# HGRN chain: level products cut into 64x64 blocks, and the two heads of a pair stepped together

A Trainium2 kernel in Tile, reviewed for correctness before it was run.

## The reference

~~~python
import jax, jax.numpy as jnp
from jax import lax
import numpy as np
D_MODEL = 1024
BATCH = 1
SEQ = 512
DEPTH = 1
MEM_LEN = 256
MIX_WIDTH = D_MODEL
HGRN_WIDTH = MIX_WIDTH // 2
MLSTM_WIDTH = MIX_WIDTH - HGRN_WIDTH
HGRN_HEADS = 4
HGRN_HEAD_DIM = HGRN_WIDTH // HGRN_HEADS
MLSTM_HEADS = 4
MLSTM_HEAD_DIM = MLSTM_WIDTH // MLSTM_HEADS
CONV_WIDTH = 5
XATTN_HEADS = 4
XATTN_HEAD_DIM = D_MODEL // XATTN_HEADS
D_FF = 4 * D_MODEL
CHUNK = 64
NORM_EPS = 1e-6
MLSTM_FGATE_BIAS = 3.0
IN_SPLITS = (HGRN_WIDTH, HGRN_WIDTH, HGRN_WIDTH, HGRN_WIDTH, HGRN_WIDTH,
             MLSTM_WIDTH, MLSTM_WIDTH, MLSTM_WIDTH, MLSTM_WIDTH,
             MLSTM_HEADS, MLSTM_HEADS, MLSTM_HEADS, MLSTM_HEADS)
D_IN = 5 * HGRN_WIDTH + 4 * MLSTM_WIDTH + 4 * MLSTM_HEADS
kernel_name = "bidir_hgrn2_mlstm_hybrid_encoder"
def rmsnorm(x, g):
    x32 = x.astype(jnp.float32)
    y = x32 * lax.rsqrt(jnp.mean(x32 * x32, axis=-1, keepdims=True) + NORM_EPS)
    return (y * g.astype(jnp.float32)).astype(x.dtype)
def head_rmsnorm(h, g, n_heads):
    b, s, w = h.shape
    h32 = h.astype(jnp.float32).reshape(b, s, n_heads, w // n_heads)
    h32 = h32 * lax.rsqrt(jnp.mean(h32 * h32, axis=-1, keepdims=True) + NORM_EPS)
    return (h32.reshape(b, s, w) * g.astype(jnp.float32)).astype(h.dtype)
def split_cols(t, sizes):
    idx = np.cumsum(np.array(sizes))[:-1].tolist()
    return jnp.split(t, idx, axis=-1)
def to_heads(t, n_heads):
    b, s, w = t.shape
    return t.reshape(b, s, n_heads, w // n_heads).transpose(0, 2, 1, 3)
def from_heads(t):
    b, h, s, d = t.shape
    return t.transpose(0, 2, 1, 3).reshape(b, s, h * d)
def to_chunks(t):
    b, h, s = t.shape[:3]
    t = t.reshape(b, h, s // CHUNK, CHUNK, *t.shape[3:])
    return jnp.moveaxis(t, 2, 0)
def from_chunks(t):
    t = jnp.moveaxis(t, 0, 2)
    b, h, n, c = t.shape[:4]
    return t.reshape(b, h, n * c, *t.shape[4:])
def flip_seq(t):
    return jnp.flip(t, axis=2)
def hgrn2_scan(q, k, v, log_f):
    b, h, _, dk = q.shape
    dv = v.shape[-1]
    tril = jnp.tril(jnp.ones((CHUNK, CHUNK), dtype=bool))
    def step(state, xs):
        qc, kc, vc, lfc = xs
        cum = jnp.cumsum(lfc, axis=-2)
        o_inter = jnp.einsum('bhtd,bhde->bhte', qc * jnp.exp(cum), state)
        diff = cum[:, :, :, None, :] - cum[:, :, None, :, :]
        decay = jnp.exp(jnp.where(tril[:, :, None], diff, -jnp.inf))
        scores = jnp.einsum('bhtd,bhsd,bhtsd->bhts', qc, kc, decay)
        o_intra = jnp.einsum('bhts,bhse->bhte', scores, vc)
        cum_last = cum[:, :, -1:, :]
        k_dec = kc * jnp.exp(cum_last - cum)
        state = (jnp.exp(cum_last[:, :, 0, :])[..., None] * state
                 + jnp.einsum('bhsd,bhse->bhde', k_dec, vc))
        return state, o_inter + o_intra
    s0 = jnp.zeros((b, h, dk, dv), jnp.float32)
    xs = tuple(to_chunks(t.astype(jnp.float32)) for t in (q, k, v, log_f))
    _, o = lax.scan(step, s0, xs)
    return from_chunks(o)
def mlstm_scan(q, k, v, ig, log_fg):
    b, h, _, d = q.shape
    tril = jnp.tril(jnp.ones((CHUNK, CHUNK), dtype=bool))
    def step(carry, xs):
        c_st, n_st, m = carry
        qc, kc, vc, igc, lfc = xs
        cum = jnp.cumsum(lfc, axis=-1)
        log_d = cum[..., :, None] - cum[..., None, :] + igc[..., None, :]
        log_d = jnp.where(tril, log_d, -jnp.inf)
        log_inter = cum + m[..., None]
        m_t = jnp.maximum(jnp.max(log_d, axis=-1), log_inter)
        d_mat = jnp.exp(log_d - m_t[..., None])
        w_inter = jnp.exp(log_inter - m_t)
        scores = jnp.einsum('bhtd,bhsd->bhts', qc, kc) * d_mat
        num = (jnp.einsum('bhts,bhse->bhte', scores, vc)
               + w_inter[..., None] * jnp.einsum('bhtd,bhde->bhte', qc, c_st))
        den = jnp.sum(scores, axis=-1) + w_inter * jnp.einsum('bhtd,bhd->bht', qc, n_st)
        h_out = num / jnp.maximum(jnp.abs(den), jnp.exp(-m_t))[..., None]
        cum_last = cum[..., -1]
        log_w = cum_last[..., None] - cum + igc
        m_new = jnp.maximum(cum_last + m, jnp.max(log_w, axis=-1))
        carry_w = jnp.exp(cum_last + m - m_new)
        k_w = kc * jnp.exp(log_w - m_new[..., None])[..., None]
        c_st = carry_w[..., None, None] * c_st + jnp.einsum('bhsd,bhse->bhde', k_w, vc)
        n_st = carry_w[..., None] * n_st + jnp.sum(k_w, axis=-2)
        return (c_st, n_st, m_new), h_out
    init = (jnp.zeros((b, h, d, d), jnp.float32),
            jnp.zeros((b, h, d), jnp.float32),
            jnp.zeros((b, h), jnp.float32))
    xs = tuple(to_chunks(t.astype(jnp.float32)) for t in (q, k, v, ig, log_fg))
    _, hs = lax.scan(step, init, xs)
    return from_chunks(hs)
def layer_lower_bounds(logits):
    p = jax.nn.softmax(logits.astype(jnp.float32), axis=1)
    c = jnp.cumsum(p, axis=1)
    return c - c[:, :1]
def lower_bounded_log_forget(z, lb):
    z = z.astype(jnp.float32)
    return jnp.logaddexp(jnp.log(lb), jnp.log1p(-lb) + jax.nn.log_sigmoid(z))
def centred_dwconv(x, w, b):
    y = lax.conv_general_dilated(
        x, w[:, None, :], window_strides=(1,),
        padding=[(CONV_WIDTH // 2, CONV_WIDTH // 2)],
        dimension_numbers=('NWC', 'WIO', 'NWC'),
        feature_group_count=x.shape[-1])
    return y + b
def token_mixer(xn, w_in, b_in, lb_fwd, lb_bwd, conv_w, conv_b, hgrn_g, mlstm_g, w_out):
    proj = xn @ w_in + b_in
    (h_q, h_f_fwd, h_f_bwd, h_i, h_g,
     m_q, m_k, m_v, m_o,
     m_ig_fwd, m_ig_bwd, m_fg_fwd, m_fg_bwd) = split_cols(proj, IN_SPLITS)
    q_h = to_heads(jax.nn.silu(h_q), HGRN_HEADS)
    v_h = to_heads(h_i, HGRN_HEADS)
    lf_fwd = to_heads(lower_bounded_log_forget(h_f_fwd, lb_fwd), HGRN_HEADS)
    lf_bwd = to_heads(lower_bounded_log_forget(h_f_bwd, lb_bwd), HGRN_HEADS)
    k_fwd = -jnp.expm1(lf_fwd)
    k_bwd = -jnp.expm1(lf_bwd)
    o_h = (hgrn2_scan(q_h, k_fwd, v_h, lf_fwd)
           + flip_seq(hgrn2_scan(flip_seq(q_h), flip_seq(k_bwd), flip_seq(v_h), flip_seq(lf_bwd))))
    hgrn_out = head_rmsnorm(from_heads(o_h).astype(xn.dtype), hgrn_g, HGRN_HEADS) * jax.nn.silu(h_g)
    qk = jax.nn.silu(centred_dwconv(jnp.concatenate([m_q, m_k], axis=-1), conv_w, conv_b))
    m_q, m_k = jnp.split(qk, 2, axis=-1)
    q_m = to_heads(m_q, MLSTM_HEADS)
    k_m = to_heads(m_k, MLSTM_HEADS) * (MLSTM_HEAD_DIM ** -0.5)
    v_m = to_heads(m_v, MLSTM_HEADS)
    ig_fwd = jnp.swapaxes(m_ig_fwd, 1, 2).astype(jnp.float32)
    ig_bwd = jnp.swapaxes(m_ig_bwd, 1, 2).astype(jnp.float32)
    lfg_fwd = jax.nn.log_sigmoid(jnp.swapaxes(m_fg_fwd, 1, 2).astype(jnp.float32))
    lfg_bwd = jax.nn.log_sigmoid(jnp.swapaxes(m_fg_bwd, 1, 2).astype(jnp.float32))
    h_m = (mlstm_scan(q_m, k_m, v_m, ig_fwd, lfg_fwd)
           + flip_seq(mlstm_scan(flip_seq(q_m), flip_seq(k_m), flip_seq(v_m),
                                 flip_seq(ig_bwd), flip_seq(lfg_bwd))))
    mlstm_out = head_rmsnorm(from_heads(h_m).astype(xn.dtype), mlstm_g, MLSTM_HEADS) * jax.nn.sigmoid(m_o)
    return jnp.concatenate([hgrn_out, mlstm_out], axis=-1) @ w_out
def cross_attention(xn, memn, w_q, w_kv, w_o):
    b, s, _ = xn.shape
    q = (xn @ w_q).reshape(b, s, XATTN_HEADS, XATTN_HEAD_DIM)
    k, v = jnp.split(memn @ w_kv, 2, axis=-1)
    k = k.reshape(b, -1, XATTN_HEADS, XATTN_HEAD_DIM)
    v = v.reshape(b, -1, XATTN_HEADS, XATTN_HEAD_DIM)
    scores = jnp.einsum('bqhd,bkhd->bhqk', q, k).astype(jnp.float32) * (XATTN_HEAD_DIM ** -0.5)
    p = jax.nn.softmax(scores, axis=-1).astype(v.dtype)
    o = jnp.einsum('bhqk,bkhd->bqhd', p, v).reshape(b, s, D_MODEL)
    return o @ w_o
def squared_relu_mlp(xn, w_up, w_down):
    return jnp.square(jax.nn.relu(xn @ w_up)) @ w_down
def setup_inputs(seed: int = 0) -> dict:
    key = jax.random.key(seed)
    ks = jax.random.split(key, 20)
    def nrm(k, shape, scale):
        return jax.random.normal(k, shape, jnp.float32) * scale
    def gain(k, shape):
        return 1.0 + 0.05 * jax.random.normal(k, shape, jnp.float32)
    fgate_offset = jnp.concatenate([jnp.zeros((D_IN - 2 * MLSTM_HEADS,), jnp.float32),
                                    jnp.full((2 * MLSTM_HEADS,), MLSTM_FGATE_BIAS, jnp.float32)])
    return {
        "x": nrm(ks[0], (BATCH, SEQ, D_MODEL), 1.0),
        "mem": nrm(ks[1], (BATCH, MEM_LEN, D_MODEL), 1.0),
        "norm_mix": gain(ks[2], (DEPTH, D_MODEL)),
        "norm_xattn": gain(ks[3], (DEPTH, D_MODEL)),
        "norm_mem": gain(ks[4], (DEPTH, D_MODEL)),
        "norm_mlp": gain(ks[5], (DEPTH, D_MODEL)),
        "norm_final": gain(ks[6], (D_MODEL,)),
        "w_in": nrm(ks[7], (DEPTH, D_MODEL, D_IN), D_MODEL ** -0.5),
        "b_in": nrm(ks[8], (DEPTH, D_IN), 0.02) + fgate_offset,
        "hgrn_lb_logits": nrm(ks[9], (2, DEPTH, HGRN_WIDTH), 0.5),
        "hgrn_norm": gain(ks[10], (DEPTH, HGRN_WIDTH)),
        "mlstm_conv_w": nrm(ks[11], (DEPTH, CONV_WIDTH, 2 * MLSTM_WIDTH), CONV_WIDTH ** -0.5),
        "mlstm_conv_b": nrm(ks[12], (DEPTH, 2 * MLSTM_WIDTH), 0.02),
        "mlstm_norm": gain(ks[13], (DEPTH, MLSTM_WIDTH)),
        "w_out": nrm(ks[14], (DEPTH, MIX_WIDTH, D_MODEL), MIX_WIDTH ** -0.5),
        "w_xq": nrm(ks[15], (DEPTH, D_MODEL, D_MODEL), D_MODEL ** -0.5),
        "w_xkv": nrm(ks[16], (DEPTH, D_MODEL, 2 * D_MODEL), D_MODEL ** -0.5),
        "w_xo": nrm(ks[17], (DEPTH, D_MODEL, D_MODEL), D_MODEL ** -0.5),
        "w_up": nrm(ks[18], (DEPTH, D_MODEL, D_FF), D_MODEL ** -0.5),
        "w_down": nrm(ks[19], (DEPTH, D_FF, D_MODEL), D_FF ** -0.5),
    }
def reference(x, mem, norm_mix, norm_xattn, norm_mem, norm_mlp, norm_final, w_in, b_in,
              hgrn_lb_logits, hgrn_norm, mlstm_conv_w, mlstm_conv_b, mlstm_norm, w_out,
              w_xq, w_xkv, w_xo, w_up, w_down):
    lb = layer_lower_bounds(hgrn_lb_logits)
    for l in range(DEPTH):
        x = x + token_mixer(rmsnorm(x, norm_mix[l]), w_in[l], b_in[l], lb[0, l], lb[1, l],
                            mlstm_conv_w[l], mlstm_conv_b[l], hgrn_norm[l], mlstm_norm[l], w_out[l])
        x = x + cross_attention(rmsnorm(x, norm_xattn[l]), rmsnorm(mem, norm_mem[l]),
                                w_xq[l], w_xkv[l], w_xo[l])
        x = x + squared_relu_mlp(rmsnorm(x, norm_mlp[l]), w_up[l], w_down[l])
    return rmsnorm(x, norm_final)
_drawn_inputs = setup_inputs
def setup_inputs(seed=0):
    import zlib
    import numpy as np
    out = dict(_drawn_inputs(seed))
    spreads = {}
    factors = {'norm_xattn': 8.0,
     'norm_mem': 8.0,
     'hgrn_norm': 2.713,
     'mlstm_conv_b': 8.0,
     'mlstm_norm': 3.136,
     'norm_mlp': 6.197}
    for name, (base, spread) in spreads.items():
        noise = np.random.default_rng([zlib.crc32(name.encode()), seed]).standard_normal(out[name].shape)
        drawn = base * np.exp(spread * noise) if base else spread * noise
        out[name] = __import__('jax').numpy.asarray(drawn.astype(out[name].dtype))
    for name, factor in factors.items():
        out[name] = (out[name] * factor).astype(out[name].dtype)
    return out
~~~

## The kernel before

This version passed the check below.

Parts that the change does not touch are left out, as marked.

~~~python
from contextlib import ExitStack
from itertools import chain
import numpy as np
import concourse.bass as bass
import concourse.tile as tile
from concourse import mybir
from concourse._compat import with_exitstack
F32 = mybir.dt.float32
F32R = mybir.dt.float32r
U8 = mybir.dt.uint8
AF = mybir.ActivationFunctionType
ALU = mybir.AluOpType
AX = mybir.AxisListType
PSUM = bass.MemoryType.PSUM
P = 128
S = 512
D = 1024
M = 256
KT = D // P
NT = S // P
NH = 4
EPS = 1e-6
NEG = -1.0e30
KSCALE = float(128 ** -0.5)
XSCALE = float(256 ** -0.5)
V_XATTN, V_MEM, V_MLP = 0, 8, 16
V_Q, V_FF, V_FB, V_G = 24, 28, 32, 36
V_MQK, V_MO, V_GATE = 40, 48, 52
V_HN, V_MN = 53, 57
V_CW, V_CB, V_LB = 61, 101, 109
NV = 117
C_ID, C_MF, C_MB, C_SEL, NC1 = 0, 128, 256, 384, 392
C_INC, C_SUF, C_ISUF, C_PRE, C_ONE = 0, 128, 256, 384, 512
NC_ = NC1 + 640
LEVELS = (1, 2, 4, 8, 16, 32, 64)
def _split_order():
    def d(m, c0, n):
        return [("d", m, 0, c0 + P * i) for i in range(n)]
    def t(m, k0, c0, n=4):
        return [("t", m, k0 + 2 * i, c0) for i in range(n)]
    seq = t("in", 0, 1536) + [("d", "gate", 0, 0)]
    for g in (0, 512, 1024, 2048):
# ... lines 43 to 57 left out
    seq += [("t", "down", 8 * f + 2 * g, 512) for f in range(4) for g in range(2)]
    return seq
SEQ = _split_order()
SIDX = {key: i for i, key in enumerate(SEQ)}
NSTREAM = len(SEQ) - 8
@with_exitstack
def trunk(ctx: ExitStack, tc: tile.TileContext, x, mem, wpk, vec, cst, lmask, rmask, rows, out):
    nc = tc.nc
    big = ctx.enter_context(tc.tile_pool(name="big", bufs=1))
    sb = ctx.enter_context(tc.tile_pool(name="sb", bufs=1))
    psm = ctx.enter_context(tc.tile_pool(name="psm", bufs=4, space=PSUM))
    pss = ctx.enter_context(tc.tile_pool(name="pss", bufs=4, space=PSUM))
    v, sc, gp, pe = nc.vector, nc.scalar, nc.gpsimd, nc.tensor
    cnt = [0]
    def nm(s):
        cnt[0] += 1
        return f"{s}_{cnt[0]}"
    def T(tag, w, bufs, dt=F32):
        return (sb if w == 516 else big).tile([P, w], dt, tag=tag, name=nm(tag), bufs=bufs)
    def mmb():
        return psm.tile([P, 512], F32, tag="mm", name=nm("mm"))
    def smb():
        return pss.tile([P, 512], F32, tag="sm", name=nm("sm"))
    def tiny(w):
        return sb.tile([P, w], F32, tag=f"tiny{w}", name=nm("tiny"), bufs=2 if w == 8 else 6)
    def ap(t, off, *dims):
        a = t[:, :]
        return bass.AP(a.tensor, a.offset + off, [list(a.ap[0])] + [list(d) for d in dims])
    A16 = lambda: T("as", 2560, 2)
    A4 = lambda dt=F32: T("a4", 1024, 10, dt)
    T2 = lambda: T("t2", 516, 5)
    G4 = lambda dt=F32: T("gate", 1024, 2, dt)
    RG = lambda: T("rg", 1024, 1)
    VV = lambda: T("vv", 516, 8)
    XT = lambda: [T("xT", 4096, 2, F32R) for _ in range(2)]
    YT1 = lambda dt=F32R: T("yT", 1024, 8, dt)
    hl = lambda t: (t[:, 0:512], t[:, 512:1024])
    cs = sb.tile([P, NC1], F32, name="cs")
    vc = sb.tile([P, NV], F32, name="vc")
    lm = sb.tile([P, len(LEVELS) * P], U8, name="lm")
# ... lines 98 to 101 left out
    misc = sb.tile([P, 64], F32, name="misc")
    nh = misc[:, 0:1]
    nh0 = misc[:, 1:2]
    gp.memset(nh0, -0.5)
    sc.activation(nh, nh0, AF.Copy)
    def load_x(t):
        nc.sync.dma_start(out=xtile[t], in_=x[t * P:t * P + P, :])
# ... lines 109 to 114 left out
    for g in range(2):
        pe.matmul(gmix[g], lhsT=one1.to_broadcast([1, P]), rhs=grow1[0:1, g * 512:g * 512 + 512], start=True, stop=True)
    def small_setup():
        lmf = A4()
        nc.sync.dma_start(out=vc, in_=vec)
        nc.sync.dma_start(out=lmf[:, 0:len(LEVELS) * P], in_=lmask)
        v.tensor_copy(lm, lmf[:, 0:len(LEVELS) * P])
        le, lr = tiny(8), tiny(8)
        lg = vc[:, V_LB:V_LB + 8]
# ... lines 124 to 131 left out
    selr = sb.tile([P, 8], F32R, name="selr")
    lb = misc[:, 10:26]
    negb = misc[:, 2:10]
    def rstd_of(ss, w, n):
        ms = tiny(w)
        v.tensor_scalar(out=ms, in0=ss, scalar1=1.0 / n, scalar2=EPS, op0=ALU.mult, op1=ALU.add)
        r = tiny(w)
        gp.tensor_tensor(out=r, in0=ms, in1=nh.to_broadcast([P, w]), op=ALU.pow)
        return r, ms
    chains = []
    turn = [0]
    rate = [1]
# ... lines 144 to 146 left out
    def tick1():
        if chains:
            turn[0] += 1
            g = chains[turn[0] % min(2, len(chains))]
            try:
                next(g)
            except StopIteration:
                chains.remove(g)
    def drain():
        while chains:
            tick()
    st_tiles, hl_tiles = {}, {}
    def load(i):
        if i >= NSTREAM or i in st_tiles:
            return
        t = T("st", 1024, 3)
        nc.sync.dma_start(out=t, in_=wpk[i])
        st_tiles[i] = t
    def split(i):
        if i >= NSTREAM or i in hl_tiles:
            return
        load(i)
        s = st_tiles[i]
        hi, lo = T("wh", 1024, 3, F32R), T("wl", 1024, 3, F32R)
        if SEQ[i][1] == "in" and i > 4:
            sc.activation(lo, s, AF.Copy, scale=-1.0)
            gp.dma_start(out=lo, in_=wpk[i], accum_op=ALU.add)
            sc.activation(hi, s, AF.Copy)
        else:
            split_out(hi, lo, s)
        hl_tiles[i] = (hi, lo)
    def weights(key):
        i = SIDX[key]
        with (tc.high_priority() if i > 2 else ExitStack()):
            for n in range(i, i + 3):
                split(n)
            load(i + 3)
        return hl_tiles[i]
    def split_out(dst_hi, dst_lo, src):
        sc.activation(dst_hi, src, AF.Copy)
        v.tensor_tensor(out=dst_lo, in0=src, in1=dst_hi.bitcast(F32), op=ALU.subtract)
    def mm3(ps, ah, al, bh, bl, first, last):
        pe.matmul(ps, lhsT=ah, rhs=bh, start=first, stop=False)
        pe.matmul(ps, lhsT=ah, rhs=bl, start=False, stop=False)
        pe.matmul(ps, lhsT=al, rhs=bh, start=False, stop=last)
    def xk(tiles, n=512):
        o = []
        for k in range(8):
            t = tiles[k // 4]
            b = (k % 4) * 2 * n
            o.append((t[:, b:b + n], t[:, b + n:b + 2 * n]))
        return o
    def proj_d(mat, c0, xs, n=512, count=2):
        for j in range(count):
            wh, wl = weights(("d", mat, 0, c0 + P * j))
            ps = mmb()
            for k in range(8):
                z = slice(k * P, k * P + P)
                mm3(ps[:, :n], wh[:, z], wl[:, z], xs[k][0], xs[k][1], k == 0, k == 7)
                if k == 3:
                    tick()
            yield ps
            tick()
    def proj_t(mat, k0, c0, xs, ntile=4, pre=None, late=False):
        acc = [mmb() for _ in range(ntile)]
        def part(t, q, w):
            for k in range(2):
                kk = 2 * q + k
                xh, xl = xs[kk][0][:, t * P:t * P + P], xs[kk][1][:, t * P:t * P + P]
                z = slice(k * 512, k * 512 + 512)
                mm3(acc[t], xh, xl, w[0][:, z], w[1][:, z], kk == 0, kk == 7)
        for q in range(2 if late else 3):
            w = weights(("t", mat, k0 + 2 * q, c0))
            for t in range(ntile):
# ... lines 221 to 223 left out
        if pre is not None:
            pre()
        tail = [(q, weights(("t", mat, k0 + 2 * q, c0))) for q in range(2 if late else 3, 4)]
        for t in range(ntile):
            for q, w in tail:
                part(t, q, w)
            yield t, acc[t]
            if t % 2 == 1:
                tick()
# ... lines 233 to 239 left out
    for t in range(4):
# ... lines 241 to 244 left out
        with tc.high_priority():
            for g in range(2):
# ... lines 247 to 249 left out
                for k in range(4):
                    pe.transpose(ps[:, k * P:k * P + P], xg[:, k * P:k * P + P], ident)
                p3 = ps[:, :].rearrange("p (k t) -> p k t", t=P)
                split_out(ap(xT[g], t * P, [1024, 4], [1, P]), ap(xT[g], 512 + t * P, [1024, 4], [1, P]), p3)
        if t < 2:
            split(t)
    small_setup()
    xs = xk(xT)
    vh = []
    def bias_row(i):
        b = T2()
        nc.sync.dma_start(out=b[:, 0:512], in_=rows[1 + i // 2:2 + i // 2, (i % 2) * 512:(i % 2) * 512 + 512].to_broadcast([P, 512]))
        return b
    bvh = bias_row(0)
    for t, ps in proj_t("in", 0, 1536, xs):
        d = VV()
        v.tensor_tensor(out=d[:, 0:512], in0=ps, in1=bvh[:, 0:512], op=ALU.add)
        vh.append(d)
    ys = [None] * 8
    def hgrn_evac(p, which, psums, st):
        for j, ps in psums:
            h = 2 * p + j
            if which == 0:
                sg = T2()
                bq = vc[:, V_Q + h:V_Q + h + 1]
                sc.activation(sg[:, 0:512], ps, AF.Sigmoid, bias=bq)
                qt = T2()
                v.scalar_tensor_tensor(out=qt[:, 0:512], in0=ps, scalar=bq, in1=sg[:, 0:512], op0=ALU.add, op1=ALU.mult)
                st[h] = {"q": qt}
            else:
                dr = which - 1
                s_ = st[h]
                if dr == 0:
                    s_["f"], s_["k"] = A4(), A4()
                z = slice(dr * 512, dr * 512 + 512)
                c = dr * 4 + h
                sg = s_["f"][:, z]
                sc.activation(sg, ps, AF.Sigmoid, bias=vc[:, V_FF + c:V_FF + c + 1])
                kk = s_["k"][:, z]
                sc.activation(kk, ps, AF.Sigmoid, bias=negb[:, c:c + 1], scale=-1.0)
                oml, lbc = lb[:, 8 + c:9 + c], lb[:, c:c + 1]
                v.tensor_scalar(out=sg, in0=sg, scalar1=oml, scalar2=lbc, op0=ALU.mult, op1=ALU.add)
                v.tensor_scalar(out=kk, in0=kk, scalar1=oml, scalar2=None, op0=ALU.mult)
    def hgrn_chain(h, s_):
        q, f, k = s_["q"], s_["f"], s_["k"]
        q2 = A4()
        v.tensor_tensor(out=q2[:, 0:512], in0=q[:, 0:512], in1=f[:, 512:1024], op=ALU.mult)
        v.tensor_tensor(out=q2[:, 512:1024], in0=q[:, 0:512], in1=f[:, 0:512], op=ALU.mult)
        A = A16()
        Adiag = ap(A, 0, [512 + P, 4], [1, P])
        kc = T2()
        v.tensor_tensor(out=kc[:, 0:512], in0=k[:, 0:512], in1=k[:, 512:1024], op=ALU.add)
        yield
        ps = smb()
        for w in range(4):
            z = slice(w * P, w * P + P)
            pe.matmul(ps[:, z], lhsT=kc[:, z], rhs=q[:, z], start=True, stop=True)
        sc.activation(Adiag, ps[:, :].rearrange("p (w t) -> p w t", t=P), AF.Copy)
        def kcomb(L):
            t = T2()
            sc.activation(t[:, 0:512].rearrange("p (b e j) -> p b e j", e=2, j=L),
                          ap(k, 0, [2 * L, 512 // (2 * L)], [512 + L, 2], [1, L]), AF.Copy)
            return t
        kc = kcomb(1)
        yield
        for li, L in enumerate(LEVELS):
            ps = smb()
            for w in range(4):
                z = slice(w * P, w * P + P)
                pe.matmul(ps[:, z], lhsT=kc[:, z],
                          rhs=ap(q2, w * P, [2 * L, P // (2 * L)], [512 + L, 2], [1, L]), start=True, stop=True)
            update(q2, k, f, L)
            if L < 64:
                kc = kcomb(2 * L)
            v.copy_predicated(Adiag, lm[:, li * P:li * P + P].unsqueeze(1).to_broadcast([P, 4, P]),
                              ps[:, :].rearrange("p (w t) -> p w t", t=P))
            yield
        ps = smb()
        for b in range(2):
            w0, w1 = slice(b * 256, b * 256 + P), slice(b * 256 + P, b * 256 + 256)
            pe.matmul(ps[:, b * 256 + P:b * 256 + 256], lhsT=k[:, w0], rhs=q2[:, 512 + b * 256 + P:512 + b * 256 + 256], start=True, stop=True)
            pe.matmul(ps[:, b * 256:b * 256 + P], lhsT=k[:, 512 + b * 256 + P:512 + b * 256 + 256], rhs=q2[:, w0], start=True, stop=True)
        sc.activation(ap(A, P, [1024 + 256, 2], [1, P]), ap(ps, P, [256, 2], [1, P]), AF.Copy)
        sc.activation(ap(A, 512, [1024 + 256, 2], [1, P]), ap(ps, 0, [256, 2], [1, P]), AF.Copy)
        update(q2, k, f, 128)
        yield
        for dr in range(2):
            ps = smb()
            for i in range(2):
                if dr == 0:
                    pe.matmul(ps[:, i * 256:i * 256 + 256], lhsT=k[:, i * P:i * P + P], rhs=q2[:, 768:1024], start=True, stop=True)
                else:
                    pe.matmul(ps[:, i * 256:i * 256 + 256], lhsT=k[:, 768 + i * P:768 + i * P + P], rhs=q2[:, 0:256], start=True, stop=True)
            dst = ap(A, 256, [512, 2], [1, 256]) if dr == 0 else ap(A, 1024, [512, 2], [1, 256])
            sc.activation(dst, ps[:, :].rearrange("p (i t) -> p i t", t=256), AF.Copy)
        yield
        ps = smb()
        for t in range(4):
            for s in range(4):
                pe.matmul(ps[:, t * P:t * P + P], lhsT=A[:, s * 512 + t * P:s * 512 + t * P + P],
                          rhs=vh[s][:, h * P:h * P + P], start=(s == 0), stop=(s == 3))
        o = T2()
        sc.activation(o[:, 0:512], ps, AF.Copy)
        yield
        yield from head_out(o, s_["gate"], V_HN + h, h)
    def update(q2, k, f, L):
        nb = 512 // (2 * L)
        if L == 128:
            qa, ta = ap(q2, 0, [896, 2], [1, P]), ap(f, 640, [-384, 2], [0, P])
            v.tensor_tensor(out=qa, in0=qa, in1=ta, op=ALU.mult)
            ka, tb = ap(k, 0, [896, 2], [1, P]), ap(f, 128, [640, 2], [0, P])
            v.tensor_tensor(out=ka, in0=ka, in1=tb, op=ALU.mult)
            return
        qa = ap(q2, 0, [512 + L, 2], [2 * L, nb], [1, L])
        ta = ap(f, 512 + L, [-(512 + L), 2], [2 * L, nb], [0, L])
        v.tensor_tensor(out=qa, in0=qa, in1=ta, op=ALU.mult)
        ka = ap(k, 0, [512 + L, 2], [2 * L, nb], [1, L])
        tb = ap(f, L, [512 - L, 2], [2 * L, nb], [0, L])
        v.tensor_tensor(out=ka, in0=ka, in1=tb, op=ALU.mult)
        if L < 128:
            fa = ap(f, 0, [512, 2], [2 * L, nb])
            fb = ap(f, L, [512, 2], [2 * L, nb])
            v.tensor_tensor(out=fa, in0=fa, in1=fb, op=ALU.mult)
    def head_out(o, gate, gcol, idx):
        junk = T2()
        ss = tiny(4)
        for t in range(4):
            z = slice(t * P, t * P + P)
            sc.activation(junk[:, z], o[:, z], AF.Square, accum_out=ss[:, t:t + 1])
        r, _ = rstd_of(ss, 4, P)
        v.tensor_tensor(out=o[:, 0:512].rearrange("p (t e) -> p t e", e=P),
                        in0=o[:, 0:512].rearrange("p (t e) -> p t e", e=P),
                        in1=r.unsqueeze(2).to_broadcast([P, 4, P]), op=ALU.mult)
        yield
        ps = smb()
        for t in range(4):
            z = slice(t * P, t * P + P)
            pe.transpose(ps[:, z], o[:, z], ident)
        v.scalar_tensor_tensor(out=gate, in0=ps, scalar=vc[:, gcol:gcol + 1], in1=gate, op0=ALU.mult, op1=ALU.mult)
        ys[idx] = hl(YT1())
        split_out(ys[idx][0], ys[idx][1], gate)
        yield
    ml = {}
    def gates_proj():
        gh, gl = weights(("d", "gate", 0, 0))
        ps = mmb()
        for k in range(8):
            z = slice(k * P, k * P + P)
            mm3(ps, gh[:, z], gl[:, z], xs[k][0], xs[k][1], k == 0, k == 7)
        grow = A4()
        sc.activation(grow[:, 0:512], ps, AF.Identity, bias=vc[:, V_GATE:V_GATE + 1])
        ml["grow"] = grow
    def gates_chain():
        grow = ml["grow"]
        ps = smb()
        for t in range(4):
            pe.transpose(ps[:, t * P:t * P + P], grow[:, t * P:t * P + P], ident)
        gt = sb.tile([P, 64], F32, name="gt")
        v.tensor_copy(gt[:, :].rearrange("p (w g h) -> p w g h", g=4, h=4), ap(ps, 0, [P, 4], [32, 4], [1, 4]))
# ... lines 409 to 425 left out
        for _ in range(4):
            yield
        tri = A4()
        nc.sync.dma_start(out=tri[:, 0:640], in_=cst[:, NC1:NC_])
        pb = smb()
        for i, c in enumerate((C_INC, C_SUF, C_ISUF, C_PRE, C_ONE)):
            pe.matmul(pb[:, i * 32:i * 32 + 32], lhsT=tri[:, c:c + P], rhs=lf, start=True, stop=True)
        bd = sb.tile([P, 128], F32, name="bd")
        b4 = lambda g, w, dr: bd[:, g * 32 + w * 8 + dr * 4:g * 32 + w * 8 + dr * 4 + 4]
# ... lines 435 to 447 left out
        ml["bd"] = lambda g, w, dr, h: bd[:, g * 32 + w * 8 + dr * 4 + h:g * 32 + w * 8 + dr * 4 + h + 1]
        yield
        lp = A4()
        gp.memset(lp[:, 0:512], 0.0)
# ... lines 452 to 454 left out
        for t in range(4):
            pe.transpose(ps[:, t * P:t * P + P], lp[:, t * P:t * P + P], ident)
        lrow = grow[:, 512:1024]
        sc.activation(lrow[0:64, 0:512], ps[0:64, :], AF.Copy)
        rm = lp[:, 512:1024]
        nc.sync.dma_start(out=rm[0:64, 0:512], in_=rmask)
        yield
        fm = A4()
        Fr, mr = fm[:, 0:512], fm[:, 512:1024]
        gp.memset(Fr[0:64, 0:512], 0.0)
        gp.memset(mr[0:64, 0:512], 0.0)
        def rows_ap(t, dr):
            a = t[0:4, 0:512] if dr == 0 else t[32:36, 0:512]
            if dr == 0:
                return a
            return bass.AP(a.tensor, a.offset + 511, [list(a.ap[0]), [-1, 512]])
        for dr in range(2):
            v.tensor_tensor_scan(out=rows_ap(mr, dr), data0=rows_ap(lrow, dr), data1=rows_ap(grow, dr),
                                 initial=0.0, op0=ALU.add, op1=ALU.max)
            v.tensor_tensor_scan(out=rows_ap(Fr, dr), data0=rows_ap(rm, dr), data1=rows_ap(lrow, dr),
                                 initial=0.0, op0=ALU.mult, op1=ALU.add)
        yield
        v.tensor_tensor(out=Fr[0:64, 0:512], in0=Fr[0:64, 0:512], in1=mr[0:64, 0:512], op=ALU.subtract)
        ar = big.tile([64, 1024], F32R, name="ar")
# ... lines 479 to 481 left out
        for t in range(4):
            pe.transpose(ps[:, t * 64:t * 64 + 64], mr[0:64, t * P:t * P + P], ident[0:64, 0:64])
        em = sb.tile([P, 32], F32, name="em")
        sc.activation(em[:, :].rearrange("p (w g h) -> p w g h", g=2, h=4), ap(ps, 0, [64, 4], [32, 2], [1, 4]), AF.Exp, scale=-1.0)
        ml["em"] = em
        yield
    mv = []
    def mv_proj():
        b = bias_row(1)
        for t, ps in proj_t("in", 0, 3584, xs):
            d = VV()
            gp.memset(ap(d, P, [129, 4], [1, 1]), 1.0)
            v.tensor_tensor(out=ap(d, 0, [129, 4], [1, P]), in0=ps[:, :].rearrange("p (h e) -> p h e", e=P),
                            in1=b[:, 0:512].rearrange("p (h e) -> p h e", e=P), op=ALU.add)
            mv.append(d)
    mq = {}
    def conv_evac(h, isk, ps):
        c = (4 if isk else 0) + h
        pad = T2()
        gp.memset(pad[:, 0:2], 0.0)
# ... lines 502 to 511 left out
        if not isk:
            mq[h] = YT1(F32)
        v.scalar_tensor_tensor(out=mq[h][:, isk * 512:isk * 512 + 512], in0=a, scalar=KSCALE if isk else 1.0,
                               in1=sg, op0=ALU.mult, op1=ALU.mult)
    def mlstm_chain(h, gate):
# ... lines 517 to 519 left out
        for dr in range(2):
            pa = smb()
            lw = selr[0:64, dr * 4 + h:dr * 4 + h + 1].to_broadcast([64, P])
            pe.matmul(pa, lhsT=lw, rhs=ar[:, 0:512], start=True, stop=False)
            pe.matmul(pa, lhsT=lw, rhs=ar[:, 512:1024], start=False, stop=True)
            am = T2()
            cm = cs[:, C_MF + dr * P:C_MF + dr * P + P]
            v.tensor_tensor(out=am[:, 0:512].rearrange("p (w t) -> p w t", t=P), in0=pa[:, :].rearrange("p (w t) -> p w t", t=P),
                            in1=cm.unsqueeze(1).to_broadcast([P, 4, P]), op=ALU.add)
            for ws in range(4):
                for wt in (range(ws, 4) if dr == 0 else range(0, ws + 1)):
                    gap = abs(wt - ws)
                    col = ws * 640 + ((wt - ws) * P if dr == 0 else (4 - ws) * P + wt * P)
                    src = (am if gap == 0 else pa)[:, wt * P:wt * P + P]
                    sc.activation(St[:, col:col + P], src, AF.Exp, bias=bcol(gap, ws, dr, h))
            yield
        for ws in range(4):
            ps = smb()
            pe.matmul(ps, lhsT=k[:, ws * P:ws * P + P], rhs=q, start=True, stop=True)
            nf = 512 - ws * P
            a = St[:, ws * 640:ws * 640 + nf]
# ... lines 541 to 543 left out
            if ws % 2 == 1:
                yield
        ho = T2()
        for wt in range(4):
            ps = smb()
            for dr in range(2):
                wss = list(range(0, wt + 1)) if dr == 0 else list(range(wt, 4))
                for i, ws in enumerate(wss):
                    col = ws * 640 + ((wt - ws) * P if dr == 0 else (4 - ws) * P + wt * P)
                    pe.matmul(ps[:, dr * 129:dr * 129 + 129], lhsT=St[:, col:col + P], rhs=mv[ws][:, h * 129:h * 129 + 129],
                              start=(i == 0), stop=(i == len(wss) - 1))
            den = ap(ps, P, [129, 2], [1, 1])
            e2 = ap(em, wt * 8 + h, [4, 2], [1, 1])
            nd = tiny(2)
            n3 = nd[:, :].unsqueeze(2)
            v.tensor_scalar(out=n3, in0=den, scalar1=-1.0, scalar2=None, op0=ALU.mult)
            v.tensor_tensor(out=n3, in0=n3, in1=den, op=ALU.max)
            v.tensor_tensor(out=n3, in0=n3, in1=e2, op=ALU.max)
            rd = tiny(2)
            v.reciprocal(rd, nd)
            z = slice(wt * P, wt * P + P)
            sc.activation(ho[:, z], ps[:, 0:P], AF.Copy, scale=rd[:, 0:1])
            v.scalar_tensor_tensor(out=ho[:, z], in0=ps[:, 129:257], scalar=rd[:, 1:2], in1=ho[:, z], op0=ALU.mult, op1=ALU.add)
            if wt % 2 == 1:
                yield
        yield from head_out(ho, gate, V_MN + h, 4 + h)
    hst = {}
    def hgrn_proj(p):
        for which, g in enumerate((0, 512, 1024)):
            for j, ps in enumerate(proj_d("in", g + 256 * p, xs)):
                hgrn_evac(p, which, [(j, ps)], hst)
    def gate_proj(c0, bcol, silu, buf=G4):
        gt = buf()
        for j, ps in enumerate(proj_d("in", c0, xs)):
            g = gt[:, j * 512:j * 512 + 512]
            b = vc[:, bcol + j:bcol + j + 1]
            sc.activation(g, ps, AF.Sigmoid, bias=b)
            if silu:
                v.scalar_tensor_tensor(out=g, in0=ps, scalar=b, in1=g, op0=ALU.add, op1=ALU.mult)
        return gt
    def qk_proj(p):
        for isk in range(2):
            for j, ps in enumerate(proj_d("in", 2560 + 512 * isk + 256 * p, xs)):
                conv_evac(2 * p + j, isk, ps)
                yield
    def hgrn_gate(p):
        gt = gate_proj(2048 + 256 * p, V_G + 2 * p, True)
        for j in range(2):
            hst[2 * p + j]["gate"] = gt[:, j * 512:j * 512 + 512]
    def hgrn_start(p):
        for j in range(2):
            chains.append(hgrn_chain(2 * p + j, hst[2 * p + j]))
    def mlstm_start(p, gt):
        for j in range(2):
            chains.append(mlstm_chain(2 * p + j, gt[:, j * 512:j * 512 + 512]))
    gates_proj()
    chains.append(gates_chain())
    hgrn_proj(0)
    drain()
    hgrn_start(0)
    hgrn_gate(0)
    hgrn_proj(1)
    list(qk_proj(0))
    hgrn_gate(1)
    drain()
    hgrn_start(1)
    for _ in range(4):
        tick()
    rate[0] = 2
    mv_proj()
    rate[0] = 1
    mo0 = gate_proj(4096, V_MO, False, RG)
    mo1 = gate_proj(4352, V_MO + 2, False)
    mt = [A4(), A4()]
    for t in range(2):
        a = mt[t]
        nc.sync.dma_start(out=a, in_=mem[t * P:t * P + P, :])
        s2_ = tiny(2)
        for c in range(2):
            jk = smb()
            sc.activation(jk, a[:, c * 512:c * 512 + 512], AF.Square, accum_out=s2_[:, c:c + 1])
        ss = tiny(1)
        v.tensor_tensor(out=ss, in0=s2_[:, 0:1], in1=s2_[:, 1:2], op=ALU.add)
        r, _ = rstd_of(ss, 1, D)
        v.tensor_scalar(out=a, in0=a, scalar1=r, scalar2=None, op0=ALU.mult)
    drain()
    mlstm_start(0, mo0)
    memT = [A4(F32R) for _ in range(4)]
    ms = [(memT[k // 2][:, (k % 2) * 512:(k % 2) * 512 + 256], memT[k // 2][:, (k % 2) * 512 + 256:(k % 2) * 512 + 512])
          for k in range(8)]
    for k in range(8):
        ps = smb()
        for t in range(2):
            pe.transpose(ps[:, t * P:t * P + P], mt[t][:, k * P:k * P + P], ident)
        g = vc[:, V_MEM + k:V_MEM + k + 1]
        hi, lo = ms[k]
        sc.activation(hi, ps[:, 0:256], AF.Copy, scale=g)
        v.scalar_tensor_tensor(out=lo, in0=ps[:, 0:256], scalar=g, in1=hi.bitcast(F32), op0=ALU.mult, op1=ALU.subtract)
    list(qk_proj(1))
    mlstm_start(1, mo1)
    kT = [A4(F32R) for _ in range(4)]
# ... lines 645 to 662 left out
    def proj_res(mat, k0, src, tgt, st, pre=None):
        for c in range(2):
            for t, ps in proj_t(mat, k0, 512 * c, src, pre=pre if c == 0 else None):
                v.tensor_tensor(out=xr[t, c], in0=ps, in1=xr[t, c], op=ALU.add)
                stats(st, t, c)
                transp(tgt, t, c)
    def transp(tgt, t, c):
        dst, gcol = tgt
        ps = smb()
        for k in range(4):
            pe.transpose(ps[:, k * P:k * P + P], xr[t, c][:, k * P:k * P + P], ident)
        for k in range(4):
            g = vc[:, gcol + 4 * c + k:gcol + 4 * c + k + 1]
            hi = dst[c][:, k * 1024 + t * P:k * 1024 + t * P + P]
            lo = dst[c][:, k * 1024 + 512 + t * P:k * 1024 + 512 + t * P + P]
            sc.activation(hi, ps[:, k * P:k * P + P], AF.Copy, scale=g)
            v.scalar_tensor_tensor(out=lo, in0=ps[:, k * P:k * P + P], scalar=g, in1=hi.bitcast(F32), op0=ALU.mult, op1=ALU.subtract)
    def rstd_tok(st, n=1.0):
        s4 = tiny(4)
        v.tensor_tensor(out=s4[:, :].unsqueeze(2), in0=ap(st, 0, [2, 4], [1, 1]), in1=ap(st, 1, [2, 4], [1, 1]), op=ALU.add)
        ms_ = tiny(4)
        v.tensor_scalar(out=ms_, in0=s4, scalar1=1.0 / D, scalar2=EPS, op0=ALU.mult, op1=ALU.add)
        return ms_
    st1 = misc[:, 26:34]
    x2T = XT()
# ... lines 688 to 690 left out
    esc = misc[:, 50:58]
    gp.tensor_tensor(out=esc[:, 0:4], in0=ms1, in1=nh.to_broadcast([P, 4]), op=ALU.pow)
    v.tensor_scalar(out=esc[:, 0:4], in0=esc[:, 0:4], scalar1=XSCALE, scalar2=None, op0=ALU.mult)
    v.tensor_scalar(out=esc[:, 4:8], in0=esc[:, 0:4], scalar1=-1.0, scalar2=None, op0=ALU.mult)
    os_ = [None] * 8
    qd = {}
    def xattn_chain(h):
# ... lines 698 to 706 left out
        for u in range(2):
# ... lines 708 to 715 left out
            for i in range(2):
                z = pr[:, i * 256:i * 256 + 256]
                v.tensor_scalar(out=z, in0=z, scalar1=rs[:, 2 * u + i:2 * u + i + 1], scalar2=None, op0=ALU.mult)
            prs.append(pr)
        yield
        pp = [smb(), smb()]
        for t in range(4):
            for j in range(2):
                c = (t % 2) * 256 + j * P
                pe.transpose(pp[j][:, t * P:t * P + P], prs[t // 2][:, c:c + P], ident)
        pT = T("as", 2560, 2, F32R)
        for j in range(2):
            split_out(pT[:, j * 1024:j * 1024 + 512], pT[:, j * 1024 + 512:j * 1024 + 1024], pp[j])
        yield
        for j in range(2):
            ps = mmb() if h < 2 else smb()
            for kt in range(2):
                vt = mvx[kt, h // 2]
# ... lines 734 to 739 left out
    for h in range(4):
        qd[h] = []
        for ps in proj_d("xq", 256 * h, x2):
            d = YT1()
            split_out(d[:, 0:512], d[:, 512:1024], ps)
            qd[h].append(d)
        chains.append(xattn_chain(h))
    st2 = misc[:, 34:42]
    x3T = XT()
# ... lines 749 to 751 left out
    r4 = tiny(4)
    gp.tensor_tensor(out=r4, in0=ms2, in1=nh.to_broadcast([P, 4]), op=ALU.pow)
    rrow = RG()
    def rms_row():
        ps = smb()
        for t in range(4):
            pe.transpose(ps[:, t * P:t * P + P], r4[:, t:t + 1].to_broadcast([P, P]), ident)
        sc.activation(rrow[:, 0:512], ps, AF.Copy)
    ORDER = ("P1", "P2", "P6", "P5", "P7", "P3", "P4")
    JOBS = [("P1", 0), ("P2", 0), ("P1", 1), ("P2", 1)] + [(p, g) for p in ORDER[2:] for g in range(2)]
    jobs_hl, sums = {}, {}
    def block(f, g, kh, c):
        return SIDX["t", "down", 8 * f + 2 * g + 4 * kh, 512 * c]
    def sum_loads(f, names):
        parts = {"T2": ((0, 1), (1, 1), (0, 0)), "U": ((0, 1), (0, 0)), "T3": ((0, 1), (1, 1))}
        for nme in names:
            t = A16() if nme != "T3" else None
            for g in range(2):
                sums[f, nme, g] = G4()[:, :] if t is None else t[:, g * 1024:g * 1024 + 1024]
        for i in range(3):
            for nme in names:
                for g in range(2):
                    if i < len(parts[nme]):
                        add_block(sums[f, nme, g], block(f, g, *parts[nme][i]), i > 0)
    def add_block(dst, idx, accumulate=True):
        kw = dict(accum_op=ALU.add) if accumulate else {}
        gp.dma_start(out=dst, in_=wpk[idx], **kw)
    PLAIN = {"P1": (0, 0), "P2": (1, 0), "P3": (1, 1)}
    SUMS = {"P6": "T2", "P5": "U", "P7": "T3", "P4": "T2"}
    def job(f, n):
        if n >= len(JOBS):
            if f < 3:
                split(SIDX["d", "up", 0, 1024 * (f + 1)] + n - len(JOBS))
            return None
        p, g = JOBS[n]
        if p in PLAIN:
            i = block(f, g, *PLAIN[p])
            split(i)
            return hl_tiles[i]
        if (f, n) not in jobs_hl:
            s_ = sums[f, SUMS[p], g]
# ... lines 793 to 795 left out
            if p == "P6":
                add_block(s_, block(f, g, 1, 0))
        return jobs_hl[f, n]
    def finish(t, r, first):
        o = 1 - first
        sc.activation(xr[t, first], xr[t, first], AF.Copy, scale=r)
        (nc.scalar if t == 3 else nc.sync).dma_start(out=out[t * P:t * P + P, first * 512:first * 512 + 512], in_=xr[t, first])
        z = xr[t, o]
        v.scalar_tensor_tensor(out=z, in0=z, scalar=r, in1=gfin[:, o * 512:o * 512 + 512], op0=ALU.mult, op1=ALU.mult)
# ... lines 805 to 807 left out
    def add_to(t, c, ps, sign, fin=False):
        z = xr[t, c]
        v.tensor_tensor(out=z, in0=z, in1=ps, op=ALU.add if sign > 0 else ALU.subtract)
        if not fin:
            return
        stats(st3, t, c)
        if t not in pieces:
            pieces[t] = c
            v.tensor_tensor(out=z, in0=z, in1=gfin[:, c * 512:c * 512 + 512], op=ALU.mult)
            return
        s1 = tiny(1)
        v.tensor_tensor(out=s1, in0=st3[:, 2 * t:2 * t + 1], in1=st3[:, 2 * t + 1:2 * t + 2], op=ALU.add)
# ... lines 820 to 822 left out
    for f in range(4):
        sta = []
        sum_loads(f, ("T2", "U", "T3") if f == 0 else ("T2",))
        for p in range(4):
            a = []
            for j in range(2):
# ... lines 829 to 833 left out
                sc.activation(y, y, AF.Square)
                a.append(y)
            if p % 2 == 0:
                a11 = A4(F32R)
# ... lines 838 to 856 left out
            e["P7"], e["P3"] = [(yb[:, u:u + 256], yb[:, 512 + u:768 + u]) for u in (0, 256)]
            sta.append(e)
        fin = f == 3
        if fin:
            gfin = RG()
            nc.sync.dma_start(out=gfin, in_=rows[3:4, :].to_broadcast([P, D]))
        X, Y, Z = [smb(), smb()], [mmb(), mmb()], [smb(), smb()]
        bank = {"P1": X, "P2": Y, "P5": Z, "P6": X, "P3": Z, "P7": X, "P4": X}
        into = {"P1": (0, 0, 1), "P2": (0, 0, 1), "P5": (2, 1, 1), "P6": (0, 1, -1), "P3": (0, 1, 1), "P7": (2, 1, -1), "P4": (2, 0, 1)}
        last = {"P2", "P3", "P7", "P4"}
        def product(p, g, u, w, first, end):
            for k in range(2):
                ah, al = [t[:, u * P:u * P + P] for t in sta[2 * g + k][p]]
                bh, bl = [t[:, k * 512:k * 512 + 512] for t in w]
                new = first and k == 0 and p in ("P1", "P2", "P5")
                fl = dict(skip_group_check=True)
                ps = bank[p][u]
                pe.matmul(ps, lhsT=ah, rhs=bh, start=new, stop=False, **fl)
                pe.matmul(ps, lhsT=ah, rhs=bl, start=False, stop=False, **fl)
                pe.matmul(ps, lhsT=al, rhs=bh, start=False, stop=end and k == 1, **fl)
        def ahead(n):
            with tc.high_priority():
# ... lines 879 to 883 left out
            if n == 8 and f < 3:
                sum_loads(f + 1, ("U", "T3"))
            return job(f, n)
        def done(p, u):
            t0, c, sign = into[p]
            add_to(t0 + u, c, bank[p][u], sign, fin and p in last)
        n = 0
        while n < len(JOBS):
            p, g = JOBS[n]
            if p == "P4":
# ... lines 894 to 906 left out
def _consts():
# ... lines 908 to 918 left out
    for j in range(8):
        c[j if j < 4 else 28 + j, C_SEL + j] = 1.0
    lmask = np.zeros((P, len(LEVELS) * P), np.float32)
    for n, L in enumerate(LEVELS):
# ... lines 923 to 925 left out
    rmask[32:, P - 1::P] = 0.0
    return c, lmask, rmask
def kernel(**inputs):
    import concourse.bacc as _bacc
# ... lines 930 to 943 left out
    for i, (kind, m, k0, c0) in enumerate(SEQ):
        W = mats[m]
        if kind == "d":
            wpk[i] = W[:, c0:c0 + P].reshape(8, P, P).transpose(1, 0, 2).reshape(P, 1024)
        else:
            wpk[i] = W[k0 * P:k0 * P + 256, c0:c0 + 512].reshape(2, P, 512).transpose(1, 0, 2).reshape(P, 1024)
    vec = np.zeros((P, NV), f32)
# ... lines 951 to 977 left out
    for name, a in (("x", x), ("mem", mem), ("wpk", wpk), ("vec", vec), ("cst", cst),
# ... lines 979 to 981 left out
        args.append(nc.dram_tensor(f"in_{name}", a.shape, mybir.dt.from_np(a.dtype), kind="ExternalInput").ap())
    o = nc.dram_tensor("out_0", (S, D), F32, kind="ExternalOutput").ap()
# ... lines 984 to 988 left out
~~~

## The change

Within each 128-token window, only the 64x64 blocks that a level can contribute to are computed. Levels 1 to 32 fill the two diagonal blocks, and level 64 fills the two off-diagonal blocks with a plain copy. Each product is a 64-column matmul placed on PSUM partitions 0-63 or 64-127. The two heads of a pair now advance in lockstep through one combined generator, and a new yield between a level's matmuls and its update lets one head's PE work cover the other's Vector and Scalar work.

~~~diff
--- before.py
+++ after.py
@@ -295,17 +295,21 @@
         q2 = A4()
         v.tensor_tensor(out=q2[:, 0:512], in0=q[:, 0:512], in1=f[:, 512:1024], op=ALU.mult)
         v.tensor_tensor(out=q2[:, 512:1024], in0=q[:, 0:512], in1=f[:, 0:512], op=ALU.mult)
         A = A16()
-        Adiag = ap(A, 0, [512 + P, 4], [1, P])
+        def half(t, step, j, i):
+            a = t[64 * j:64 * j + 64, :]
+            return bass.AP(a.tensor, a.offset + 64 * i, [list(a.ap[0]), [step, 4], [1, 64]])
         kc = T2()
         v.tensor_tensor(out=kc[:, 0:512], in0=k[:, 0:512], in1=k[:, 512:1024], op=ALU.add)
         yield
         ps = smb()
         for w in range(4):
-            z = slice(w * P, w * P + P)
-            pe.matmul(ps[:, z], lhsT=kc[:, z], rhs=q[:, z], start=True, stop=True)
-        sc.activation(Adiag, ps[:, :].rearrange("p (w t) -> p w t", t=P), AF.Copy)
+            for j in range(2):
+                z = slice(w * P + 64 * j, w * P + 64 * j + 64)
+                pe.matmul(ps[64 * j:64 * j + 64, z], lhsT=kc[:, z], rhs=q[:, z], start=True, stop=True)
+        for j in range(2):
+            sc.activation(half(A, 512 + P, j, j), half(ps, P, j, j), AF.Copy)
         def kcomb(L):
             t = T2()
             sc.activation(t[:, 0:512].rearrange("p (b e j) -> p b e j", e=2, j=L),
                           ap(k, 0, [2 * L, 512 // (2 * L)], [512 + L, 2], [1, L]), AF.Copy)
@@ -314,16 +318,27 @@
         yield
         for li, L in enumerate(LEVELS):
             ps = smb()
             for w in range(4):
-                z = slice(w * P, w * P + P)
-                pe.matmul(ps[:, z], lhsT=kc[:, z],
-                          rhs=ap(q2, w * P, [2 * L, P // (2 * L)], [512 + L, 2], [1, L]), start=True, stop=True)
+                for j in range(2):
+                    ks = kc[:, w * P + 64 * j:w * P + 64 * j + 64]
+                    if L == 64:
+                        i = 1 - j
+                        rhs = q2[:, w * P + i * 576:w * P + i * 576 + 64]
+                    else:
+                        i = j
+                        rhs = ap(q2, w * P + 64 * i, [2 * L, 64 // (2 * L)], [512 + L, 2], [1, L])
+                    pe.matmul(ps[64 * j:64 * j + 64, w * P + 64 * i:w * P + 64 * i + 64], lhsT=ks, rhs=rhs, start=True, stop=True)
+            yield
             update(q2, k, f, L)
             if L < 64:
                 kc = kcomb(2 * L)
-            v.copy_predicated(Adiag, lm[:, li * P:li * P + P].unsqueeze(1).to_broadcast([P, 4, P]),
-                              ps[:, :].rearrange("p (w t) -> p w t", t=P))
+            for j in range(2):
+                if L == 64:
+                    sc.activation(half(A, 512 + P, j, 1 - j), half(ps, P, j, 1 - j), AF.Copy)
+                else:
+                    v.copy_predicated(half(A, 512 + P, j, j), lm[64 * j:64 * j + 64, li * P + 64 * j:li * P + 64 * j + 64].unsqueeze(1).to_broadcast([64, 4, 64]),
+                                      half(ps, P, j, j))
             yield
         ps = smb()
         for b in range(2):
             w0, w1 = slice(b * 256, b * 256 + P), slice(b * 256 + P, b * 256 + 256)
@@ -590,10 +605,17 @@
         gt = gate_proj(2048 + 256 * p, V_G + 2 * p, True)
         for j in range(2):
             hst[2 * p + j]["gate"] = gt[:, j * 512:j * 512 + 512]
     def hgrn_start(p):
-        for j in range(2):
-            chains.append(hgrn_chain(2 * p + j, hst[2 * p + j]))
+        def both(gs):
+            while gs:
+                for g in list(gs):
+                    try:
+                        next(g)
+                    except StopIteration:
+                        gs.remove(g)
+                yield
+        chains.append(both([hgrn_chain(2 * p + j, hst[2 * p + j]) for j in range(2)]))
     def mlstm_start(p, gt):
         for j in range(2):
             chains.append(mlstm_chain(2 * p + j, gt[:, j * 512:j * 512 + 512]))
     gates_proj()
~~~

## The check

The check is the build for the chip, then a run in the instruction-level simulator with its race detector on. The run must end, and the outputs must be finite and agree with the reference within bounds. The ways it can end:

A. it passes
B. a data race: two accesses to the same memory (SBUF, PSUM or DRAM) that nothing orders, a PSUM bank conflict among them
C. a semaphore race: a wait that different increments can meet, or an increment or clear that is not ordered with a wait and can change what the wait sees
D. deadlock or hang: instructions wait on each other for ever, whether the build finds the cycle, the simulator stops, or the run times out
E. NaN or inf turns up in an output or on the way
F. wrong values: finite, but they differ from the reference by more than the check allows
G. a read of memory that was never written or still holds another tile's data, or an access out of bounds
H. the build refuses the kernel: no space, an operand or instruction that the hardware rules do not allow, or a check of the builder such as low-precision accumulation
I. the chip stops the program with an error

## The review, before the run

**Block arithmetic (safe).**
- `half(A, 512 + P, j, i)` covers partitions 64j..64j+63 and columns 640w + 64i. Those are the old `Adiag` windows cut in four.
- For L < 64, `ap(q2, w * P + 64 * i, [2 * L, 64 // (2 * L)], [512 + L, 2], [1, L])` names the same elements as the old 128-wide pattern restricted to half i.
- For L = 64, the old pattern's e = 0 and e = 1 start at wP and wP + 576, which is `i * 576`.

**Initialisation (safe).** The first copy fills blocks (j, j) before any `copy_predicated`. Level 64 fills (j, 1-j) in full, so all of `A` is written before the `vh` product. Each `half(ps, ...)` read covers exactly what that level's matmuls wrote.

**PSUM (safe).** Every matmul is its own `start=True, stop=True` group, so clearing written-bits loses no partial sum. Output partition 64 with 64 columns is a legal column tile. Evacuations follow the matmuls through Tile's tracking. Lockstep holds two `sm` banks of four across a yield.

**Vector operands (safe).** Mask, `A` and `ps` all start at partition 64j, with shape [64, 4, 64].

**Other slots (safe).**
- `as`: two `A` tiles of two slots.
- `a4`: f, k, q2 for two heads plus f, k for the next two is 10 of 10, as before.
- `gate` is set by `hgrn_gate(0)` long before `head_out`.

**The `t2` tag: five slots.** Here lockstep changes what is live at once. Ticks after `hgrn_start(0)`, with `rate` 1:
- `hgrn_gate(0)` gives t1-t4.
- `hgrn_proj(1)` gives t5-t16. Its `which == 0` pass stores `qt` for heads 2 and 3. Both stay live until `hgrn_start(1)`.
- `qk_proj(0)` gives t17-t24, with a `conv_evac` after t17, t19, t21 and t23.

Tick k now runs step k of both heads. Steps 1 and 2 are setup, 3-16 are seven levels of two yields, 17 is L = 128, 18 is the `dr` block, 19 is `o = T2()`, and 20 is `head_out` with `junk = T2()`.

At t19 both heads write their `o`. The second `conv_evac` follows, before t20. Live `t2` tiles are then qt2, qt3, o0 and o1: four. `pad = T2()` takes the fifth.

If the accumulator `a` in `conv_evac` is also a T2, it needs a sixth slot. Its lines are not shown, but a five-tap stencil over `pad` cannot run in place.

Could a slot come free in time?
- o0 and o1 are released only after `head_out`, whose Square writes `junk`. That is a `t2` tile first written later in code order.
- qt2 and qt3 are released only after the matmul with `kc` of heads 2 and 3, also a later `t2` tile.
- `pad` waits for the ops that write `a`.

Every release sits behind the blocked allocation. Reordering other ready work cannot help, so the build finds a cycle.

The old version escaped this. Its heads alternated ticks over 14 yields, so only one head had reached `o` (t23) at the last `conv_evac`. That made qt2, qt3 and one `o`, plus two for the convolution: exactly five.

The other convolutions fit. After t17 no `kc` is live, and after t21 both `o` tiles are finished. In pair 1, two `o` tiles and one `junk` make three.

**Numerics.** The products and order of updates are unchanged. No new overflow path appears.

Least trusted place: `both(...)` putting two `o = T2()` tiles in front of the `conv_evac` that follows t19.

A 0.28, B 0.02, C 0.01, D 0.60, E 0.01, F 0.02, G 0.01, H 0.04, I 0.01

Forecast: D

## The result

The version deadlocked.

~~~text
DeadlockException: Deadlock detected!
Tile vv_573_3405 (needed by I-3406, InstDMACopy from kernel.py::681) is waiting for a slot of tag 'vv' of pool 'sb' (bufs=8); all of that tag's slots are held by vv_297_1957, vv_298_1966, vv_305_2009, vv_306_2018, vv_56_316, vv_57_324, vv_58_332, vv_59_340.
Tile t2_209_1381 (needed by I-1382, InstTensorScalarPtr from kernel.py::522) is waiting for a slot of tag 't2' of pool 'sb' (bufs=5); all of that tag's slots are held by t2_140_872, t2_150_940, t2_205_1344, t2_207_1363, t2_208_1377.
Tile wl_275_1759 (needed by I-1760, InstActivation from kernel.py::172) is waiting for a slot of tag 'wl' of pool 'big' (bufs=3); all of that tag's slots are held by wl_237_1520, wl_241_1554, wl_264_1664.
Tile wh_274_1758 (needed by I-1762, InstActivation from kernel.py::174) is waiting for a slot of tag 'wh' of pool 'big' (bufs=3); all of that tag's slots are held by wh_236_1519, wh_240_1553, wh_263_1663.
Tile st_296_1949 (needed by I-1950, InstDMACopy from kernel.py::163) is waiting for a slot of tag 'st' of pool 'big' (bufs=3); all of that tag's slots are held by st_265_1668, st_276_1763, st_287_1858.
Tile mm_261_1661 (needed by I-1714, InstMatmult from kernel.py::189) is waiting for a slot of tag 'mm' of pool 'psm' (bufs=4); all of that tag's slots are held by mm_222_1419, mm_232_1481, mm_259_1659, mm_260_1660.
If the tiles on a line above must be live at the same time, raise bufs= for their tag or give some of them another tag.
  line 1006, in kernel: with tile.TileContext(nc) as tc:
~~~

## The repair

A later version passed the same check. Against the failing version:

~~~diff
--- before.py
+++ after.py
@@ -322,19 +322,18 @@
                 for j in range(2):
                     ks = kc[:, w * P + 64 * j:w * P + 64 * j + 64]
                     if L == 64:
                         i = 1 - j
                         rhs = q2[:, w * P + i * 576:w * P + i * 576 + 64]
                     else:
                         i = j
                         rhs = ap(q2, w * P + 64 * i, [2 * L, 64 // (2 * L)], [512 + L, 2], [1, L])
                     pe.matmul(ps[64 * j:64 * j + 64, w * P + 64 * i:w * P + 64 * i + 64], lhsT=ks, rhs=rhs, start=True, stop=True)
-            yield
             update(q2, k, f, L)
             if L < 64:
                 kc = kcomb(2 * L)
             for j in range(2):
                 if L == 64:
                     sc.activation(half(A, 512 + P, j, 1 - j), half(ps, P, j, 1 - j), AF.Copy)
                 else:
                     v.copy_predicated(half(A, 512 + P, j, j), lm[64 * j:64 * j + 64, li * P + 64 * j:li * P + 64 * j + 64].unsqueeze(1).to_broadcast([64, 4, 64]),
                                       half(ps, P, j, j))
~~~

## Why

**The lines.** Two additions act together. `both(...)` in `hgrn_start` makes each tick run one step of both heads. The new `yield` after a level's matmuls gives each of the seven levels two steps. The `t2` tag has five slots (`T2 = lambda: T("t2", 516, 5)`).

**Where the steps fall.**
- With the extra `yield`, a chain's steps are: 1-2 setup, 3-16 levels, 17 for L = 128, 18 the `dr` block, 19 `o = T2()`, 20 `junk = T2()`, 21 the transposes of `head_out`.
- The product loop ticks at `k == 3` and again after each yielded result. So `hgrn_gate(0)` gives ticks 1-4, `hgrn_proj(1)` 5-16 and `qk_proj(0)` 17-24.
- Tick 19 is the mid-product tick of the second query block. Both heads take `o` there, and `conv_evac` follows at once.

**The holders.** Tile names come from one counter.
- Tick 19 takes a PSUM tile and an `o` for each head. That fits `t2_205` and `t2_207`, with one name between them.
- `t2_208` is then `pad`. The waiter `t2_209` is first written by the TensorScalarPtr at line 522, inside the part of `conv_evac` not printed.
- `t2_140` and `t2_150` are the two `qt` tiles of heads 2 and 3. The nine names between them are two `kcomb` tiles, three weight tiles, one `mm`, two `sm` and the `sg` of head 3.

**The cycle.** In code order the holders are qt, qt, `o`, `o`, `pad`; the waiter `t2_209` comes next.
- `o` is released only after `head_out`, whose Square writes `junk`, a later `t2` tile.
- Each `qt` is released only after a matmul that takes its `kc`, a later `t2` tile of pair 1.
- `pad` waits for the convolution that writes `t2_209`.

Tiles of one tag are first written in code order, so no release can come before the blocked allocation.

**The other lines follow from this one.**
- Counting names on gives `mm_222` and `mm_232` as the two key-block products. Their evacuations need `t2` slots behind `t2_209`.
- `mm_259` to `mm_262` are the four accumulators of `mv_proj`. The first two hold slots and `mm_261` waits.
- The `wh`, `wl` and `st` streams then stop because their tiles cannot be consumed. The `vv` line stops later still: four of its holders, `vv_56` to `vv_59`, are the `vh` tiles that pair 1 has yet to read.
- The `t2` waiter, I-1382, has the lowest instruction number of the six.

**The repair.** Deleting that one `yield` is the whole printed change. The chain drops to 14 steps.
- `o` is taken at tick 12 and `junk` at tick 13, inside `hgrn_proj(1)`. Its later passes, `which` 1 and 2, take no `t2` tile.
- Demand there is two `qt`, two `o` and one `junk`: five. The second `junk` reuses the first one's slot, because nothing reads `junk` after the Squares.
- Both heads finish by tick 14, before the first `conv_evac`.

This is a cure for this schedule, since six tiles are no longer needed at once. It does not silence a check. It leaves no spare slot, so a later shift in tick counts could bring the cycle back.

The 64x64 blocks and `both(...)` stay in the version that passed, so neither is a fault alone. The extra `yield` without `both(...)` was not run. A sixth `t2` slot, as the tool suggests, was not run, and whether SBUF has room for it is not shown.

## On a chip

No program reaches the chip: the exception is raised when the `TileContext` closes, at build time. It is a cycle in the order of slot allocation, and nothing shown says the blocks or matmuls themselves would do harm on hardware. This rests on the tool message and the code.

## The review in hindsight

The review was right in letter and in place. The step that decided it numbered the ticks, put both `o = T2()` at t19, and counted "qt2, qt3, o0 and o1: four" plus `pad` before the `conv_evac` that follows. The tool's holders match that list tile for tile.

It then checked that every release lies behind the blocked allocation, which is what turns a shortage into a cycle. Its comparison with the old schedule (one `o` at t23, exactly five tiles) explained why the same tag had been enough before.

One link stayed conditional: whether the convolution's accumulator is a `t2` tile, since those lines are left out. The review inferred it from the five-tap stencil, and the message settled it with `t2_209` at line 522. There is no real flaw in the argument.

## What to carry to other kernels

When a change adds or moves a `yield`, or steps two generators together, count again which tiles of each shared tag are live at every point where other code takes one. The step count decides what overlaps. For a full tag, list each holder and ask whether its release needs a later tile of the same tag; if all do, no reordering helps and the build finds a cycle. In a message with many waiters, start from the lowest instruction number and test whether the others follow from it.
